# Two-layer transformer trunk with global attention, neighbourhood attention and MLPs

A Trainium2 kernel in Tile, and a series of changes to it. Each change is traced through the code, then its result is given.

Each fp32 operand of `mm3` is split into a rounded `F32R` high part and a low remainder, and `mm3` accumulates three TensorE products per contraction step in a PSUM bank. Weights stream through the `wring` pool: `wload` fills a `raw` tile by DMA and splits it into a `wh` and a `wl` tile, two slots per tag. In `attn1`, `project` returns generators that trace key, query and value projections piece by piece between the softmax steps of the running head pair. `down` sums MLP products into `y` tiles, and for the last layer `closing` normalises each token tile and, for all but tile 9, defers its second part to the next tile. Semaphores follow from tracked reads and writes of tiles; slots are granted at a tile's first write, in code order within a tag.

## The inputs

The reference program's inputs, by name, type and shape:

~~~text
x: float32 [1, 1024, 1024]
c: float32 [1, 1024]
ctx: float32 [1, 256, 1024]
c_ctx: float32 [1024]
ada_w: float32 [2, 1024, 6144]
ada_b: float32 [2, 6144]
ln1_g: float32 [2, 1024]
ln1_b: float32 [2, 1024]
ln2_g: float32 [2, 1024]
ln2_b: float32 [2, 1024]
mlp_w1: float32 [2, 1024, 4096]
mlp_w2: float32 [2, 4096, 1024]
mla_w_dq: float32 [1, 1024, 512]
mla_q_norm: float32 [1, 512]
mla_w_uq: float32 [1, 512, 1536]
mla_w_dkv: float32 [1, 1024, 320]
mla_kv_norm: float32 [1, 256]
mla_w_ukv: float32 [1, 256, 2048]
mla_w_o: float32 [1, 1024, 1024]
na_w_qkv: float32 [1, 1024, 3072]
na_b_qkv: float32 [1, 3072]
na_rpb: float32 [1, 16, 15, 31]
na_w_o: float32 [1, 1024, 1024]
gqa_w_qkv: float32 [0, 1024, 1536]
gqa_q_norm: float32 [0, 128]
gqa_k_norm: float32 [0, 128]
gqa_w_o: float32 [0, 1024, 1024]
~~~

## The kernel

This version passes the check below. Parts that the changes do not touch are left out, as marked.

~~~python
import math
from contextlib import ExitStack
import numpy as np
import concourse.bass as bass
import concourse.tile as tile
from concourse import mybir
from concourse.masks import make_identity
F32 = mybir.dt.float32
F32R = mybir.dt.float32r
AF = mybir.ActivationFunctionType
ALU = mybir.AluOpType
AX = mybir.AxisListType.X
PSUM = bass.MemoryType.PSUM
DRAM = bass.MemoryType.DRAM
P = 128
D = 1024
KD = 8
NCTX = 256
NLAT = 1024
NTOK = NCTX + NLAT
GR = [(0, 256), (256, 512), (768, 512)]
ALPHA = math.sqrt(2.0)
LN_EPS = 1e-5
RMS_EPS = 1e-6
H0 = 8
SCALE0 = 192.0 ** -0.5
NFF = 32
NEG = -1e30
def grp_of(t):
    for g, (o, n) in enumerate(GR):
        if o <= t * P < o + n:
            return g, t * P - o
    raise ValueError(t)
class Trunk:
    def __init__(self, tc, ins, out):
        self.tc = tc
        self.nc = tc.nc
        self.a = ins
        self.out = out
    def f(self, ap):
        return ap.bitcast(F32)
    def split_ps(self, hi, lo, ps):
        nc = self.nc
        nc.scalar.copy(hi, ps)
        nc.vector.tensor_tensor(lo, ps, self.f(hi), op=ALU.subtract)
    def split_sb(self, hi, lo, src, hi_eng="act", lo_eng="pool"):
        nc = self.nc
        h = nc.scalar.copy(hi, src) if hi_eng == "act" else nc.vector.tensor_copy(hi, src)
        e = nc.gpsimd if lo_eng == "pool" else nc.vector
        return h, e.tensor_tensor(lo, src, self.f(hi), op=ALU.subtract)
    def mm3(self, out, ah, al, bh, bl, first, last, more=False):
        mm = self.nc.tensor.matmul
        mm(out, lhsT=ah, rhs=bh, start=first, stop=False, skip_group_check=more)
        mm(out, lhsT=ah, rhs=bl, start=False, stop=False, skip_group_check=more)
        return mm(out, lhsT=al, rhs=bh, start=False, stop=last, skip_group_check=more)
    def after(self, f, *ins):
        with ExitStack() as es:
            for i in ins:
                es.enter_context(self.tc.issue_after(i.ins))
            return f()
    def setup(self, es):
        nc, tc, a = self.nc, self.tc, self.a
        cp = es.enter_context(tc.tile_pool(name="const", bufs=1))
        self.cp = cp
        edge = es.enter_context(tc.tile_pool(name="edge", bufs=1, side="right"))
        nc.vector.memset(edge.tile([P, 56], F32, name="edge"), 0.0)
        self.dp = es.enter_context(tc.tile_pool(name="dram", bufs=1, space=DRAM))
        self.wp = es.enter_context(tc.tile_pool(name="wring", bufs=1))
        self.psp = es.enter_context(tc.tile_pool(name="psum", bufs=1, space=PSUM))
        cv = cp.tile([P, KD, 2], F32, name="cv")
        nc.scalar.dma_start(cv, a["cvec"])
        self.ident = cp.tile([P, P], F32, name="ident")
        make_identity(nc, self.ident)
        self.expo = cp.tile([P, 1], F32, name="expo")
        nc.vector.memset(self.expo, -0.5)
        self.sT = cp.tile([P, KD, 32], F32, name="sT")
        nc.vector.memset(self.sT, 0.0)
        e = cp.tile([P, KD, 2], F32, name="cve")
# ... lines 79 to 82 left out
        self.mc = [[cp.tile([P, 16, 2], F32, name=f"mc{l}{g}") for g in range(3)] for l in range(2)]
        self.hs = [[cp.tile([P, 2, KD], F32, name=f"hs{i}{v}") for v in range(2 if i != 2 else 1)] for i in range(3)]
        self.grow = [[self.dp.tile([2, D], F32, name=f"grow{l}{i}") for i in range(2)] for l in range(2)]
    def consts(self):
        nc, cp, a = self.nc, self.cp, self.a
        self.cols = cp.tile([P, 4, 2, KD], F32, name="cols")
        nc.sync.dma_start(self.cols, a["lncols"])
        self.bcol = cp.tile([P, 24], F32, name="bcol")
        nc.sync.dma_start(self.bcol, a["bqkv"])
        self.bqs = cp.tile([P, 8], F32, name="bqs")
        nc.vector.tensor_scalar(self.bqs, self.bcol[:, 0:8], 0.125, None, op0=ALU.mult)
    def bank(self, tag, name, shape=(P, 512)):
        return self.psp.tile(list(shape), F32, tag=tag, bufs=2 if tag == "t" else 3, name=name)
    def wload(self, src, shape, nm, hi_eng="act", lo_eng="pool"):
        raw = self.wp.tile(shape, F32, tag="raw", bufs=3, name=f"raw{nm}")
        self.nc.sync.dma_start(raw, src)
        h = self.wp.tile(shape, F32R, tag="wh", bufs=2, name=f"wh{nm}")
        lo = self.wp.tile(shape, F32R, tag="wl", bufs=2, name=f"wl{nm}")
        self.split_sb(h, lo, raw, hi_eng, lo_eng)
        return h, lo
    def mods(self, pool, l, g, early=None):
# ... lines 104 to 106 left out
        if first:
            bias = pool.tile([P, 2, 512], F32, tag="adab", bufs=1, name="adab00")
            nc.scalar.dma_start(bias[0:64], a["adab0"])
        def step(k, hv=0):
# ... lines 111 to 120 left out
            else:
                w = pool.tile([P, 2048], F32, tag="adaw", bufs=2, name=f"adaw{l}{g}{k}")
# ... lines 123 to 127 left out
        def fin(hv=0):
# ... lines 129 to 132 left out
            else:
                both = pool.tile([P, 2, 512], F32, tag="adab", bufs=1, name=f"adab{l}{g}")
# ... lines 135 to 180 left out
    def rope(self, pool, out, src, t, nh):
# ... lines 182 to 185 left out
        t1 = pool.tile([P, nh, 64], F32, tag="rp1", bufs=2, name="rp1")
        t2 = pool.tile([P, nh, 64], F32, tag="rp2", bufs=2, name="rp2")
# ... lines 188 to 194 left out
    def rstd(self, out, in_, mul, eps):
        nc = self.nc
        nc.vector.tensor_scalar(out, in_, mul, eps, op0=ALU.mult, op1=ALU.add)
        nc.gpsimd.tensor_tensor(out, out, self.expo, op=ALU.pow)
    def p1(self, es):
        nc, tc, a = self.nc, self.tc, self.a
        ckp = es.enter_context(tc.tile_pool(name="ckp", bufs=1, side="right"))
        self.ck = [[ckp.tile([P, 3, n], F32R, name=f"ck{g}{b}") for b in range(2)] for g, (o, n) in enumerate(GR)]
        with ExitStack() as q:
            cqp = q.enter_context(tc.tile_pool(name="cqp", bufs=1, reuse_waits="tile"))
            self.rc = cqp.tile([P, 8, 64], F32, name="rc")
            self.rs = cqp.tile([P, 8, 64], F32, name="rs")
            qn = cqp.tile([P, 512], F32, name="qn")
            kn = cqp.tile([P, 256], F32, name="kn")
            ap = q.enter_context(tc.tile_pool(name="adap", bufs=1))
            def early(i, hv):
                if hv == 0:
                    return cqp.tile([P, 2, 2, 512], F32, tag=f"cq{1 + i // 2}{i % 2}", bufs=1, name=f"adawe{i}")
                return ap.tile([P, 2, 2, 512], F32, tag="adaw", bufs=2, name=f"adawf{i}")
# ... lines 214 to 216 left out
            self.cq = [[cqp.tile([P, 4, n], F32R, tag=f"cq{g}{b}", bufs=1, name=f"cq{g}{b}") for b in range(2)]
                       for g, (o, n) in enumerate(GR)]
            with ExitStack() as s:
                wp = s.enter_context(tc.tile_pool(name="wdq", bufs=1))
                xrs = []
                def load_x(sg):
                    xr = wp.tile([P, KD, 256], F32, tag="xr", bufs=2, name=f"xr{sg}")
                    nc.sync.dma_start(xr, a["xT"][sg])
                    xrs.append(xr)
                load_x(0)
                wq = []
                for k in range(KD):
                    w = self.wp.tile([P, 832], F32, tag="raw", bufs=3, name=f"wr{k}")
                    ld = nc.sync.dma_start(w, a["wdqkv"][k])
                    h = wp.tile([P, 832], F32R, name=f"wdh{k}")
                    lo = wp.tile([P, 832], F32R, name=f"wdl{k}")
# ... lines 233 to 237 left out
                def later():
                    nc.sync.dma_start(self.rc, a["ropec"])
                    nc.sync.dma_start(self.rs, a["ropes"])
                    nc.sync.dma_start(qn, a["qnorm"].partition_broadcast(P))
                    nc.sync.dma_start(kn, a["kvnorm"].partition_broadcast(P))
                    self.consts()
                self.after(later, ld)
                for sg in range(5):
# ... lines 246 to 253 left out
                    for k in range(KD):
                        nc.vector.tensor_scalar(xr[:, k, :], xr[:, k, :], self.mc[0][0][:, 8 + k, v:v + 1],
                                                self.mc[0][0][:, k, v:v + 1], op0=ALU.mult, op1=ALU.add)
                        h = wp.tile([P, 256], F32R, tag="hh", bufs=9, name=f"hh{sg}{k}")
                        lo = wp.tile([P, 256], F32R, tag="hl", bufs=9, name=f"hl{sg}{k}")
# ... lines 259 to 261 left out
                    for tt in range(2):
# ... lines 263 to 272 left out
                        cqn = wp.tile([P, 4, P], F32, tag="cqn", bufs=2, name=f"cqn{t}")
                        sq = cqn.rearrange("p a b -> p (a b)")
                        st = self.cp.tile([P, 4], F32, tag="st", bufs=3, name=f"st{t}")
# ... lines 276 to 282 left out
                        ckn = wp.tile([P, 384], F32, tag="ckn", bufs=2, name=f"ckn{t}")
# ... lines 284 to 288 left out
                        else:
                            kp = wp.tile([P, 1, 64], F32, tag="kp", bufs=1, name=f"kp{t}")
# ... lines 291 to 304 left out
    def p1b(self):
        nc, tc, a = self.nc, self.tc, self.a
        self.qd = [[self.dp.tile([P, 2, n], F32, name=f"qd{h}_{g}") for g, (o, n) in enumerate(GR)]
                   for h in range(H0)]
        self.qs = [[self.dp.tile([P, n], F32, name=f"qs{h}_{g}") for g, (o, n) in enumerate(GR)]
                   for h in range(H0)]
        with tc.tile_pool(name="p1b", bufs=1, reuse_waits="tile") as sp:
            def pe(hg):
                h, lo = self.wload(a["wuqp"][hg], [P, 4, 256], f"p{hg}")
                for g, (o, n) in enumerate(GR):
                    qr = []
                    for i in range(n // P):
# ... lines 317 to 322 left out
                        r = sp.tile([P, 4, 2, 64], F32, tag="qr", bufs=8, name=f"qr{hg}{t}")
                        if g == 0:
                            nc.scalar.copy(r[:, :, 0, :], pp.rearrange("p (a b) -> p a b", b=64))
                        else:
                            x = sp.tile([P, 4, 64], F32, tag="qx", bufs=2, name=f"qx{hg}{t}")
# ... lines 328 to 331 left out
                    for hh in range(4):
# ... lines 333 to 335 left out
                        st = sp.tile([P, 512], F32R, tag="qst", bufs=2, name=f"qst{hg}{g}{hh}")
# ... lines 337 to 341 left out
            def nope(pr):
                h, lo = self.wload(a["wuqn"][pr], [P, 4, 256], f"n{pr}")
                for h2 in range(2):
                    hs = slice(h2 * P, (h2 + 1) * P)
                    for g, (o, n) in enumerate(GR):
# ... lines 347 to 350 left out
                        st = sp.tile([P, 2, 512], F32R, tag="qn", bufs=3, name=f"qnn{pr}{h2}{g}")
# ... lines 352 to 359 left out
    def attn0(self):
        nc, tc, a = self.nc, self.tc, self.a
        self.od = [self.dp.tile([P, H0, 256], F32, name=f"od{i}") for i in range(5)]
        with ExitStack() as es:
            ap, v0, kp, qp, sp, v1 = (es.enter_context(tc.tile_pool(name=n, bufs=1, reuse_waits="tile"))
                                      for n in ("at0a", "at0v", "at0k", "at0q", "at0", "at0w"))
            def proj(pr):
                wh, wl = self.wload(a["wukv"][pr], [P, 2, 512], f"kv{pr}")
                ks, vs = [[None] * 3, [None] * 3], [None] * 10
                def key(h2, g):
                    n = GR[g][1]
                    hs = slice(h2 * P, (h2 + 1) * P)
                    kh = kp.tile([P, n], F32R, tag=f"kh{g}", bufs=2, name=f"kh{pr}{h2}{g}")
                    kl = kp.tile([P, n], F32R, tag=f"kl{g}", bufs=2, name=f"kl{pr}{h2}{g}")
# ... lines 374 to 379 left out
                def val(t):
                    g, off = grp_of(t)
                    vp = v1 if pr % 2 else v0
                    vh = vp.tile([P, 256], F32R, tag="vh", bufs=10, name=f"vh{pr}{t}")
                    vl = vp.tile([P, 256], F32R, tag="vl", bufs=10, name=f"vl{pr}{t}")
# ... lines 385 to 395 left out
            def load_q(h, g):
                n = GR[g][1]
                q = qp.tile([P, 2, 512], F32R, tag="q", bufs=4, name=f"q{h}{g}")
                nc.sync.dma_start(self.f(q[:, :, 0:n]), self.qd[h][g])
                s = qp.tile([P, 512], F32R, tag="qs", bufs=4, name=f"qs{h}{g}")
                nc.sync.dma_start(self.f(s[:, 0:n]), self.qs[h][g])
                return q, s
            def softmax(h, t, q, kt, gks):
# ... lines 404 to 406 left out
                st = sp.tile([P, 6], F32, tag="st", bufs=8, name=f"st{h}{t}")
                p = sp.tile([P, NTOK], F32, tag="p", bufs=5, name=f"p{h}{t}")
# ... lines 409 to 428 left out
            def pv(h, h2, pair, ps_, nb, vs):
                po = self.bank("u", f"po{h}{pair}", (P, 256))
                hs = slice(h2 * P, (h2 + 1) * P)
                for b in range(0, nb, 2):
# ... lines 433 to 437 left out
                    th = sp.tile([P, 2, 256], F32R, tag="th", bufs=6, name=f"th{h}{pair}{b}")
                    tl = sp.tile([P, 2, 256], F32R, tag="tl", bufs=6, name=f"tl{h}{pair}{b}")
# ... lines 440 to 443 left out
                o = sp.tile([P, 256], F32, tag="o", bufs=2, name=f"o{h}{pair}")
# ... lines 445 to 450 left out
            for h in range(H0):
# ... lines 452 to 463 left out
                for pair in range(5):
                    pl = [softmax(h, t, qs_[grp_of(t)[0]], ks[h2], [0] if pair == 0 else [0, 1, 2])
                          for t in (pair * 2, pair * 2 + 1)]
                    if pend is not None:
                        pv(*pend)
                    pend = (h, h2, pair, pl, 2 if pair == 0 else 10, vs)
                    want = total * (h2 * 5 + pair + 1) // 9
                    if h2 == 0 and pair == 3:
                        want = max(want, 3)
                    while todo and done < want:
                        self.after(todo.pop(0), self.mark)
                        done += 1
                    if h >= 1 and extra:
                        self.after(extra.pop(0), self.mark)
            pv(*pend)
    def bcast(self, pool, src, nm, tag=None):
        t = pool.tile([P, D], F32, tag=tag or nm, bufs=1, name=nm)
        self.nc.sync.dma_start(t, src.partition_broadcast(P))
        return t
    def normalise(self, pool, t, z, xh, halves=None, parts=1):
        nc = self.nc
        st = self.cp.tile([P, 2, 6], F32, tag="bn", bufs=2, name=f"bn{t}")
        for i in range(2):
            if halves is not None:
                halves(i)
            nc.vector.bn_stats(st[:, i, :], z[:, i * 512:(i + 1) * 512])
        mv = self.cp.tile([P, 4], F32, tag="mv", bufs=2, name=f"mv{t}")
# ... lines 491 to 493 left out
        for c in range(0, D, D // parts):
            nc.scalar.activation(xh[:, c:c + D // parts], z[:, c:c + D // parts], AF.Identity, scale=mv[:, 2:3],
                                 bias=mv[:, 3:4])
    def to_hT(self, pool, tag, xhs, pair, hs, nm):
        nc = self.nc
        g, off = grp_of(pair * 2)
        hT = self.hT_tiles(g, pair, nm)
        for k2 in range(KD // 2):
            pt = self.bank("t", f"ht{nm}{pair}{k2}", (P, 2, 256))
# ... lines 503 to 506 left out
            for c in range(2):
                k = k2 * 2 + c
                tmp = pool.tile([P, tag[1]], F32, tag=tag[0], bufs=3, name=f"htmp{nm}{pair}{k}")[:, 0:256]
                nc.scalar.activation(tmp, pt[:, c, :], AF.Identity, scale=hs[:, 0, k:k + 1], bias=hs[:, 1, k:k + 1])
                h, lo = hT[k]
                self.split_sb(h[:, off:off + 256], lo[:, off:off + 256], tmp, hi_eng="dve", lo_eng="pool" if k % 2 else "dve")
    def to_hF(self, xhs, pair, hs, nm):
        nc = self.nc
        g, off = grp_of(pair * 2)
        if g not in self.hf:
            self.hf[g] = self.hfp.tile([P, KD, GR[g][1]], F32, name=f"hf{nm}{g}")
        for k2 in range(KD // 2):
            pt = self.bank("t", f"ht{nm}{pair}{k2}", (P, 2, 256))
            for c in range(2):
                for i in range(2):
                    k = k2 * 2 + c
                    nc.tensor.transpose(pt[:, c, i * P:(i + 1) * P], xhs[i][:, k * P:(k + 1) * P], self.ident)
            for c in range(2):
                k = k2 * 2 + c
                nc.scalar.activation(self.hf[g][:, k, off:off + 256], pt[:, c, :], AF.Identity,
                                     scale=hs[:, 0, k:k + 1], bias=hs[:, 1, k:k + 1])
    def hT_tiles(self, g, pair, nm):
        n = GR[g][1]
        key = (nm, g)
        pool = self.hp0 if g == 0 else self.hp
        if key not in self.hT:
            self.hT[key] = [tuple(pool.tile([P, n], F32R, tag=f"hT{g}_{k}_{b}", bufs=1, name=f"hT{nm}{g}{k}{b}")
                                  for b in range(2)) for k in range(KD)]
        return self.hT[key]
    def wo(self, l, w_dram, resid, hsi, nm, pools=None):
        nc, tc, a = self.nc, self.tc, self.a
        pairs = list(range(5)) if l == 0 else list(range(1, 5))
        self.x1 = {}
        with ExitStack() as es:
            def pool(n):
                return es.enter_context(tc.tile_pool(name=f"{n}{l}", bufs=1, reuse_waits="tile"))
            wp, op, *gp = pools or (pool("wow"), pool("woo"))
            sp = pool("wo")
            gp = gp[0] if gp else sp
            w = []
            def load_w(k):
                wr = self.wp.tile([P, D], F32, tag="raw", bufs=3, name=f"wor{l}{k}")
                nc.sync.dma_start(wr, w_dram[k * P:(k + 1) * P, :])
                h = wp.tile([P, D], F32R, name=f"woh{l}{k}")
                lo = wp.tile([P, D], F32R, name=f"wol{l}{k}")
                self.split_sb(h, lo, wr, lo_eng="pool" if k % 2 else "dve")
                w.append((h, lo))
            def load_o(t):
                pair, i = divmod(t, 2)
                o = self.wp.tile([P, KD, P], F32, tag="raw", bufs=3, name=f"or{l}{t}")
                nc.sync.dma_start(o, self.od[pair][:, :, i * P:(i + 1) * P])
                oh = op.tile([P, KD, P], F32R, tag="oh", bufs=2, name=f"oh{l}{t}")
                ol = op.tile([P, KD, P], F32R, tag="ol", bufs=2, name=f"ol{l}{t}")
                self.split_sb(oh, ol, o, lo_eng="dve")
                return oh, ol
            gates, os_, xs_ = {}, {}, {}
            def load_x(t):
                tag, n = ("xr", 4) if l == 0 else (f"x{t // 2 % 2}", 2)
                x = sp.tile([P, D], F32, tag=tag, bufs=n, name=f"xr{l}{t}")
                nc.sync.dma_start(x, resid(t))
                if l == 1:
                    nc.gpsimd.tensor_tensor(x, x, lg, op=ALU.mult)
                    nc.vector.tensor_tensor(x, x, lb, op=ALU.add)
                return x
# ... lines 571 to 580 left out
            def mm(t, o, pys, k):
                for n in range(2):
                    ns = slice(n * 512, (n + 1) * 512)
                    self.mm3(pys[n], o[0][:, k, :], o[1][:, k, :], w[k][0][:, ns], w[k][1][:, ns],
                             k == 0, k == KD - 1)
            def banks(t):
                return [self.bank("ud"[n], f"py{l}{t}{n}") for n in range(2)]
            for pair in pairs:
# ... lines 589 to 592 left out
                for i in range(2):
# ... lines 594 to 601 left out
                    for n in range(2):
                        ns = slice(n * 512, (n + 1) * 512)
                        ty = sp.tile([P, 512], F32, tag="ty", bufs=1, name=f"ty{l}{t}{n}")
# ... lines 605 to 608 left out
                    self.x1[t] = self.dp.tile([P, D], F32, name=f"x1d{l}{t}")
# ... lines 610 to 613 left out
    def mlp(self, l, first, nm2, hpools=None):
        for _ in self.upg:
            pass
        first.close()
        self.down(l, nm2, hpools)
    def up(self, l, first, front, late):
        nc, tc, a = self.nc, self.tc, self.a
        A, B, T, raws = {}, {}, {}, {}
        NP = NFF // 2
# ... lines 623 to 625 left out
        def blocks(g, names):
            for i, n in enumerate(names):
                blk[n] = self.hf[g][:, i % 2 * 4:i % 2 * 4 + 4]
        def opnd(p, n, tags=None):
            tags = tags or [early.get(n + b, n + b) for b in "hl"]
            A[n] = [(self.up_pool if t in "u0u1u2" else p).tile([P, 4, 512], F32R, tag=t, bufs=1, name=f"{n}{b}{l}")
                    for b, t in zip("hl", tags)]
        def split(n):
            for j in range(0, 4, 2):
                self.split_sb(A[n][0][:, j:j + 2], A[n][1][:, j:j + 2], blk[n][:, j:j + 2], lo_eng="dve")
        def comb(o, x, y, op):
            for j in range(0, 4, 2):
                nc.vector.tensor_tensor(blk[o][:, j:j + 2], blk[x][:, j:j + 2], blk[y][:, j:j + 2], op=op)
        def load(fp, i):
            f = 2 * fp + i
            r = self.wp.tile([P, KD, P], F32, tag="raw", bufs=3, name=f"w1r{l}{f}")
            nc.sync.dma_start(r, a["w1"][l, f])
            raws[fp, i] = r
        def pair(ring, fp, n):
            p, tags = (self.wp, ("wh", "wl")) if ring == "w" else (self.ws, ("th", "tl"))
            return [p.tile([P, KD, P], F32R, tag=t, bufs=2, name=f"{t}{l}{fp}{n}") for t in tags]
        def halves(fp, names, h, lo):
            for i, n in enumerate(names):
                B[fp, n] = (h[:, 4 * i:4 * i + 4], lo[:, 4 * i:4 * i + 4])
        def X(fp, ring="w", eng="pool"):
            h, lo = pair(ring, fp, "x")
            self.split_sb(h, lo, raws[fp, 0], lo_eng=eng)
            halves(fp, ("11", "21"), h, lo)
        def Y(fp, ring="w", eng="pool"):
            h, lo = pair(ring, fp, "y")
            s = slice(0, 8) if l == 0 or fp in plain else slice(4, 8)
            self.split_sb(h[:, s], lo[:, s], raws[fp, 1][:, s], lo_eng=eng)
            halves(fp, ("12", "22"), h, lo)
        def Ta(fp, eng="pool"):
            t = T[fp] = tp.tile([P, KD, P], F32, tag="ta", bufs=1, name=f"ta{l}{fp}")
            r0, r1 = raws[fp, 0], raws[fp, 1]
            nc.vector.tensor_tensor(t[:, 0:4], r1[:, 0:4], r0[:, 0:4], op=ALU.subtract)
            nc.vector.tensor_tensor(t[:, 4:8], r1[:, 4:8], t[:, 0:4], op=ALU.subtract)
            h, lo = pair("s", fp, "a")
            self.split_sb(h, lo, t, lo_eng=eng)
            halves(fp, ("T1", "T2"), h, lo)
        def Tb(fp, eng="pool"):
            t = T.pop(fp)
            r0, r1 = raws[fp, 0], raws[fp, 1]
            nc.vector.tensor_tensor(t[:, 0:4], r1[:, 4:8], r1[:, 0:4], op=ALU.subtract)
            nc.vector.tensor_tensor(t[:, 4:8], r0[:, 4:8], t[:, 4:8], op=ALU.subtract)
            h, lo = pair("s", fp, "b")
            self.split_sb(h, lo, t, lo_eng=eng)
            halves(fp, ("T3", "T4"), h, lo)
        def prod(ps, w, x, first, last):
            for k in range(4):
                self.mm3(ps, w[0][:, k, :], w[1][:, k, :], x[0][:, k, :], x[1][:, k, :],
                         first and k == 0, k == 3, not first)
        def put(u, f, g):
            self.put = nc.scalar.copy(u[:, 0], self.f(u[:, 1]))
            nc.vector.tensor_tensor(u[:, 1], self.f(u[:, 1]), self.f(u[:, 0]), op=ALU.subtract)
            nc.scalar.dma_start(self.ud[f][g], self.f(u))
        def out_tile(n, nm_):
            return ep.tile([P, 2, 512], F32R, tag="uhl", bufs=6, name=f"uhl{nm_}")[:, :, 0:n]
        def from_ps(ps, f, g, u, act=False):
            r = self.f(u[:, 1])
            nc.scalar.activation(r, ps, AF.Relu)
            if act:
                nc.scalar.activation(r, r, AF.Square)
            else:
                nc.vector.scalar_tensor_tensor(r, ps, 0.0, r, op0=ALU.max, op1=ALU.mult)
            put(u, f, g)
        def from_sb(ps, x, f, g, nm_):
            u = out_tile(512, nm_)
            r = self.f(u[:, 1])
            nc.vector.tensor_tensor(r, ps, x, op=ALU.add)
            nc.scalar.activation(r, r, AF.Relu)
            nc.scalar.activation(r, r, AF.Square)
            put(u, f, g)
        blocks(1, ("A11", "A12", "S2", "S4"))
        if l == 0:
            hc = [first.tile([P, KD, 256], F32R, name=f"hc{i}") for i in range(2)]
# ... lines 703 to 719 left out
        with ExitStack() as es:
            ap = es.enter_context(tc.tile_pool(name=f"ma{l}", bufs=1, reuse_waits="tile", side="right" if l else "left"))
            for n in (("px", "S3", "A21", "A22", "S2", "S1", "ev") if l else
                      ("S2", "S1h", "ev", "A21", "A22", "S1", "px")):
                if n == "px":
                    px = ap.tile([P, 512], F32, name=f"p1x{l}")
                elif n == "ev":
                    ev = [ap.tile([P, 4, 512], F32R, tag=t, bufs=1, name=f"ev{l}{t}") for t in ("S4h", "S4l")]
# ... lines 728 to 730 left out
            tp = es.enter_context(tc.tile_pool(name=f"mT{l}", bufs=1, reuse_waits="tile", side="right" if l else "left"))
# ... lines 732 to 739 left out
            def ev_tile(n):
                turn[0] += 1
                return ev[turn[0] % 4][:, :, 0:n]
# ... lines 743 to 754 left out
            def half(fp, n, x):
                q = self.bank("ud"[turns[0] % 2], f"pl{l}{fp}{n}{x}")
                turns[0] += 1
                for i in range(2):
                    prod(q, B[fp, ("11", "21", "12", "22")[2 * n + i]], A[f"A{x}{i + 1}"], i == 0, i == 1)
                from_ps(q, 2 * fp + n, x, ev_tile(512), True)
# ... lines 761 to 795 left out
            ep = es.enter_context(tc.tile_pool(name=f"me{l}", bufs=1, reuse_waits="tile"))
            def ctx(fp, n):
                if l == 0:
                    context(fp, n, out_tile(256, f"x{fp}{n}"))
            def x2(fp, eng="pool"):
                X(fp, eng=eng)
            for fp in range(len(plain), NP):
# ... lines 803 to 809 left out
                def step():
                    if todo:
                        todo.pop(0)()
                pa, pb, pc = (self.bank("ud"[fp % 2], f"s{x}{l}{fp}") for x in "abc")
                def sb(n):
                    return ep.tile([P, 512], F32, tag=n, bufs=1, name=f"{n}{l}{fp}")
# ... lines 816 to 846 left out
    def down(self, l, nm2, hpools):
# ... lines 848 to 851 left out
        with ExitStack() as es:
            def pool(n, st=es, **kw):
                return st.enter_context(tc.tile_pool(name=f"{n}{l}", bufs=1, reuse_waits="tile", **kw))
# ... lines 855 to 860 left out
            y = {t: yp.tile([P, D], F32, name=f"y{l}{t}") for p in (pairs[::-1] if l else pairs) for t in (2 * p, 2 * p + 1)}
            gates, aff = {}, []
            def gate(v):
                if v not in gates:
                    gates[v] = self.after(lambda: self.bcast(ep, self.grow[l][1][v], f"g2{l}{v}", f"row{v}"), self.loaded)
                return gates[v]
            def weights(bi, fs):
                ws = []
                for i, f in enumerate(fs):
                    wr = self.wp.tile([P, D], F32, tag="raw", bufs=3, name=f"w2r{l}{f}")
                    nc.sync.dma_start(wr, a["mlp_w2"][l, f * P:(f + 1) * P, :])
                    if l == 1 and bi == len(sizes) - 1:
                        nc.gpsimd.tensor_tensor(wr, wr, gate(0), op=ALU.mult)
                    p, tags, n = (xp, ("xh", "xl"), 4) if bi % 2 else ((self.wp, ("wh", "wl"), 2) if i % 2 else
                                                                      (self.ws, ("th", "tl"), 2))
                    h, lo = (p.tile([P, D], F32R, tag=t, bufs=n, name=f"w2{t}{l}{f}") for t in tags)
                    self.split_sb(h, lo, wr)
                    ws.append((h, lo))
                return ws
            def residual(t):
                if not aff:
                    for n in ("ln1_g", "ln1_b"):
                        x = self.bcast(rp, a[n][l], f"{n}{l}", f"row{len(aff)}")
                        nc.vector.tensor_scalar(x, x, ALPHA, None, op0=ALU.mult)
                        aff.append(x)
                x = ep.tile([P, D], F32, tag="xr", bufs=2, name=f"xa{l}{t}")
                nc.sync.dma_start(x, self.x1[t])
                nc.gpsimd.tensor_tensor(x, x, aff[0], op=ALU.mult)
                nc.gpsimd.tensor_tensor(x, x, aff[1], op=ALU.add)
                self.x1[t] = self.dp.tile([P, D], F32, name=f"x1e{l}{t}")
                nc.scalar.dma_start(self.x1[t], x)
            def prep(t, v):
                x = ep.tile([P, D], F32, tag="xr", bufs=2, name=f"xq{l}{t}")
                nc.sync.dma_start(x, self.x1[t])
                nc.gpsimd.tensor_tensor(y[t], y[t], gate(v), op=ALU.mult)
                nc.vector.tensor_tensor(y[t], y[t], x, op=ALU.add)
            fin, ring = [], [0]
            rest = []
            def closing(t, product):
                if not fin:
                    for n in "gb":
                        fin.append(self.after(lambda: self.bcast(ep, a[f"ln2_{n}"][l], f"ln2{n}{l}", f"row{len(fin) + 1}"),
# ... lines 903 to 905 left out
                mv = self.cp.tile([P, 4], F32, tag="mv", bufs=2, name=f"mv{l}m{t}")
                st = self.cp.tile([P, 2, 6], F32, tag="bn", bufs=2, name=f"bn{l}m{t}")
                for n in range(2):
# ... lines 909 to 912 left out
                    else:
                        m = nc.vector.tensor_tensor_reduce(z[:, ns], py, z[:, ns], scale=1.0, scalar=0.0, op0=ALU.add,
                                                           op1=ALU.add, accum_out=st[:, n, 0:1])
                    if n == 0 and rest:
                        self.after(rest.pop(), m)
                hs = [slice(0, 512), slice(512, D)]
                if t == 9:
                    nc.vector.bn_aggr(mv[:, 0:2], st)
                    self.rstd(mv[:, 2:3], mv[:, 1:2], 1.0, LN_EPS)
                    for c in hs:
                        nc.vector.scalar_tensor_tensor(z[:, c], z[:, c], mv[:, 0:1], fin[0][:, c],
                                                       op0=ALU.subtract, op1=ALU.mult)
                    for c in hs:
                        nc.vector.scalar_tensor_tensor(z[:, c], z[:, c], mv[:, 2:3], fin[1][:, c],
                                                       op0=ALU.mult, op1=ALU.add)
# ... lines 928 to 930 left out
                sq = ep.tile([P, D], F32, tag="sq", bufs=1, name=f"sq{t}")
                nc.scalar.activation(sq, z, AF.Square, bias=mv[:, 0:1], accum_out=mv[:, 1:2])
                def second():
                    x, o = hs
                    self.rstd(mv[:, 2:3], mv[:, 1:2], 1.0 / D, LN_EPS)
                    nc.vector.scalar_tensor_tensor(z[:, x], z[:, x], mv[:, 0:1], fin[0][:, x], op0=ALU.add, op1=ALU.mult)
                    nc.vector.tensor_tensor(mv[:, 3:4], mv[:, 0:1], mv[:, 2:3], op=ALU.mult)
                    nc.scalar.activation(z[:, o], z[:, o], AF.Identity, scale=mv[:, 2:3], bias=mv[:, 3:4])
                    nc.vector.scalar_tensor_tensor(z[:, x], z[:, x], mv[:, 2:3], fin[1][:, x], op0=ALU.mult, op1=ALU.add)
                    nc.gpsimd.tensor_tensor(z[:, o], z[:, o], fin[0][:, o], op=ALU.mult)
                    nc.gpsimd.tensor_tensor(z[:, o], z[:, o], fin[1][:, o], op=ALU.add)
                    nc.scalar.dma_start(dst, z)
                rest.append(second)
            def load(bi, fs, p):
                g, off = grp_of(2 * p)
                u = self.up_pool.tile([P, 4, 2, 256], F32R, tag=f"u{ring[0] % 3}", bufs=1, name=f"ub{l}{bi}{p}")
                ring[0] += 1
                for i, f in enumerate(fs):
                    self.loaded = nc.sync.dma_start(self.f(u[:, i]), self.ud[f][g][:, :, off:off + 256])
                return u
            def products(bi, t, i, u, w2, n):
                ns = slice(n * 512, (n + 1) * 512)
                sl = slice(i * P, (i + 1) * P)
                py = self.bank("ud"[n], f"py{l}{bi}{t}{n}")
                for c, (wh, wl) in enumerate(w2):
                    self.mm3(py, u[:, c, 0, sl], u[:, c, 1, sl], wh[:, ns], wl[:, ns], c == 0, c == len(w2) - 1)
                return py, ns
# ... lines 958 to 965 left out
            for bi, fs in enumerate(blocks):
# ... lines 967 to 972 left out
                for p in pairs:
                    v = 1 if p == 0 else 0
                    u = us.pop(p) if p in us else load(bi, fs, p)
                    for i in range(2):
                        t = 2 * p + i
                        if final and l == 1:
                            closing(t, lambda n: products(bi, t, i, u, w2, n))
                            continue
                        if final:
                            pys = [products(bi, t, i, u, w2, n) for n in range(2)]
                            def half(n, t=t, pys=pys):
                                py, ns = pys[n]
                                ty = ep.tile([P, 512], F32, tag="r", bufs=2, name=f"ty{l}{t}{n}")
                                nc.vector.tensor_tensor(ty, py, gates[v][:, ns], op=ALU.mult)
                                nc.gpsimd.tensor_tensor(y[t][:, ns], y[t][:, ns], ty, op=ALU.add)
                            self.normalise(ep, f"{l}m{t}", y[t], y[t], half)
                            if t >= 2:
                                self.x2[t] = self.dp.tile([P, D], F32, name=f"x2d{t}")
                                nc.scalar.dma_start(self.x2[t], y[t])
                            if i == 1:
                                self.to_hT(ep, ("htmp", 256), [y[t - 1], y[t]], p, self.hs[1][v], nm2)
                            continue
                        for n in range(2):
# ... lines 996 to 1000 left out
                        if bi == len(blocks) - 2:
                            prep(t, v)
                    if nw is None and not final:
                        nw = self.after(lambda: weights(bi + 1, blocks[bi + 1]), self.put)
                    if 1 <= bi < len(blocks) - 2 and order:
                        self.after(lambda: residual(order.pop(0)), self.loaded, self.mark)
                w2 = nw
    def attn1(self, nm, last):
        nc, tc, a = self.nc, self.tc, self.a
        self.od = [None] + [self.dp.tile([P, KD, 256], F32, name=f"oe{i}") for i in range(1, 5)]
        hf = (slice(0, 64), slice(64, 128))
        with ExitStack() as es:
            sp, qp, k1, k0, v0, v1 = (es.enter_context(tc.tile_pool(name=n, bufs=1, reuse_waits="tile"))
                                      for n in ("at1", "at1q", "at1k", "at1j", "at1v", "at1w"))
            kp, vp = (k0, k1), (v0, v1)
            def project(p):
                ws, qS = {}, {}
                kS = kp[p % 2].tile([P, 2, NTOK], F32R, tag="kS", bufs=1, name=f"kS{p}")
                vS = vp[p % 2].tile([P, 10, 2, P], F32R, tag="vS", bufs=1, name=f"vS{p}")
                def mm(s, g):
                    n = GR[g][1]
                    if s not in ws:
                        ws[s] = self.wload(a["nqkv"][s, p], [P, KD, P], f"n{p}{s}")
                    pj = self.bank("u", f"nj{p}{s}{g}")
                    hT = self.hT[(nm, g)]
                    wh, wl = ws[s]
                    for k in range(KD):
                        if k in (2, 4, 6):
                            yield
                        self.mm3(pj[:, 0:n], wh[:, k, :], wl[:, k, :], hT[k][0], hT[k][1], k == 0, k == KD - 1)
                    tmp = sp.tile([P, 512], F32, tag="jt", bufs=2, name=f"njt{p}{s}{g}")
                    scale, bias = (0.125, self.bqs[:, p:p + 1]) if s == 0 else (1.0, self.bcol[:, s * 8 + p:s * 8 + p + 1])
                    def put(o, d):
                        nc.scalar.activation(o, pj[d, 0:n], AF.Identity, scale=scale, bias=bias[d, :])
                    put(tmp[:, 0:n], slice(0, P))
                    return tmp[:, 0:n], put
                def query(g):
                    x, put = yield from mm(0, g)
                    q = qp.tile([P, 2, 2, 512], F32R, tag="qS", bufs=3, name=f"qS{p}{g}")
# ... lines 1040 to 1042 left out
                    for b in range(2):
                        d, e = hf[b], hf[1 - b]
                        nc.gpsimd.tensor_tensor(q[d, b, 1, :], x[d, :], self.f(q[d, b, 0, :]), op=ALU.subtract)
                        nc.scalar.copy(q[e, b, 1, :], self.f(q[d, b, 0, :]))
                        nc.vector.tensor_copy(q[e, b, 0, :], self.f(q[d, b, 1, :]))
                    qS[g] = q
                def key(g):
                    o, n = GR[g]
                    x, put = yield from mm(1, g)
                    for b in range(2):
                        put(kS[hf[b], b, o:o + n], hf[b])
                    for b in range(2):
                        d, e = hf[b], hf[1 - b]
                        nc.gpsimd.tensor_tensor(kS[e, b, o:o + n], x[d, :], self.f(kS[d, b, o:o + n]),
                                                op=ALU.subtract)
                def val(g):
                    o, n = GR[g]
                    x, _ = yield from mm(2, g)
# ... lines 1061 to 1067 left out
                    nc.scalar.copy(vh, src)
                    nc.vector.tensor_tensor(vS[:, t0:t0 + m, :, 64:128], src, self.f(vh), op=ALU.subtract)
                early = [(key, 0), (key, 1), (query, 1), (key, 2), (val, 0)]
                late = [(val, 1), (val, 2)]
                def pieces(order):
                    for f, g in order:
                        yield from f(g)
                        yield
                return (qS, kS, vS), pieces(early), (pieces(late), pieces([(query, 2)]))
            def load_bias(p, b):
                gm = sp.tile([P, 896], F32, tag="gm", bufs=2, name=f"gm{p}{b}")
                nc.sync.dma_start(gm, a["rpbx"][p * 2 + b])
                return gm
            def lat(j):
                return list(range(max(j - 1, 0), min(j + 1, 7) + 1))
            def slot(i, j):
                return (i - (0 if j < 4 else 3)) * 2 + j % 4
            def softmax(p, b, j, qS, kS, sc, i, gm):
                q = qS[1 + j // 4]
                ql = slice((j % 4) * P, (j % 4 + 1) * P)
                ks = lat(j)
                nl = len(ks) * P
                o = NCTX + ks[0] * P
                mm = nc.tensor.matmul
                st = sp.tile([P, 6], F32, tag="st", bufs=8, name=f"nst{p}{b}{j}")
                pp = sp.tile([P, 640], F32, tag="pp", bufs=4, name=f"pp{p}{b}{j}")
# ... lines 1094 to 1097 left out
                go = 384 if j == 0 else (640 if j == 7 else 0)
                nc.vector.tensor_tensor_reduce(pp[:, 256:256 + nl], sl[:, 0:nl], gm[:, go:go + nl], scale=1.0,
                                               scalar=-3e38, op0=ALU.add, op1=ALU.max, accum_out=st[:, 0:1])
                nc.vector.tensor_scalar(pp[:, 0:256], sc[:, i, :], 1.0, None, op0=ALU.mult, op1=ALU.max,
                                        accum_out=st[:, 1:2])
                nc.vector.tensor_reduce(st[:, 2:3], st[:, 0:2], axis=AX, op=ALU.max, negate=True)
                n = 256 + nl
                nc.scalar.activation(pp[:, 0:n], pp[:, 0:n], AF.Exp, bias=st[:, 2:3], accum_out=st[:, 3:4])
                nc.vector.reciprocal(st[:, 4:5], st[:, 3:4])
                if p == 7 and j % 2:
                    nc.gpsimd.tensor_tensor(pp[:, 0:n], pp[:, 0:n], st[:, 4:5].broadcast_to([P, n]), op=ALU.mult)
                else:
                    nc.vector.tensor_scalar(pp[:, 0:n], pp[:, 0:n], st[:, 4:5], None, op0=ALU.mult)
                return pp
            def scores(p, half, b, pi, cur, gm):
                qS, kS, vS = cur
                sc = self.bank("d", f"sc{p}{half}{b}{pi}", (P, 2, 256))
                return [softmax(p, b, half * 4 + pi * 2 + i, qS, kS, sc, i, gm) for i in range(2)]
            acc = {}
            def fill():
                def step():
                    while todo and next(todo[0], 0) == 0:
                        todo.pop(0)
                self.after(step, self.mark)
            def transposes(p, half, b, pi, pps):
                nm_ = f"{p}{half}{b}"
                if pi == 0:
                    acc["tc"] = [sp.tile([P, 2, 512], F32R, tag=f"tc{x}", bufs=1, name=f"tc{nm_}{x}")
                                 for x in range(2)]
                    acc["tl"] = [sp.tile([P, 12, P], F32R, tag=f"tl{x}", bufs=1, name=f"tl{nm_}{x}")
# ... lines 1128 to 1133 left out
                fill()
                csl = slice(pi * 256, (pi + 1) * 256)
                self.split_ps(tc_[0][:, :, csl], tc_[1][:, :, csl], pt.rearrange("p c i q -> p c (i q)"))
                for i in range(2):
# ... lines 1138 to 1148 left out
            def values(p, half, b, cur, ot):
# ... lines 1150 to 1167 left out
                to = sp.tile([P, 512], F32, tag="jt", bufs=2, name=f"nto{nm_}")
# ... lines 1169 to 1173 left out
            def drain():
                for _ in todo.pop(0):
                    pass
# ... lines 1177 to 1180 left out
            def finish(p, half, b, pi, pps, cur, late):
                transposes(p, half, b, pi, pps)
                if pi == 1:
                    if half == 0 and b == 0 and todo and todo[0] is late[0]:
                        drain()
                    if b == 0:
                        ots[half] = sp.tile([P, 512], F32, tag="ot", bufs=1, name=f"not{p}{half}")
# ... lines 1188 to 1212 left out
    def run(self, es):
# ... lines 1214 to 1218 left out
        def pool(st, name, **kw):
            return st.enter_context(tc.tile_pool(name=name, bufs=1, reuse_waits="tile", **kw))
        self.hT = {}
        h, w = ExitStack(), ExitStack()
        def hpools():
            self.hp = pool(h, "hT", side="right")
            self.hp0 = pool(h, "hT0", side="right")
        def front(l):
            self.ud = [[self.dp.tile([P, 2, n], F32, name=f"ud{l}_{f}_{g}") for g, (o, n) in enumerate(GR)]
                       for f in range(NFF)]
            st, m, f = ExitStack(), ExitStack(), ExitStack()
            first = pool(m, "mA0", side="right") if l == 0 else None
            def late():
                self.ws = pool(st, f"ws{l}")
                self.up_pool = pool(st, f"mu{l}")
# ... lines 1234 to 1244 left out
        def last():
            h.close()
            box.extend(pool(w, n, side="right") for n in ("wow1", "woo1", "wog1"))
# ... lines 1248 to 1253 left out
def layout(i):
# ... lines 1255 to 1294 left out
    def index(kts, j):
        kr = np.tile(qr, len(kts))
# ... lines 1297 to 1308 left out
def kernel(**inputs):
# ... lines 1310 to 1314 left out
    aps = {k: nc.dram_tensor("in_" + k, v.shape, F32, kind="ExternalInput").ap() for k, v in arrays.items()}
    out = nc.dram_tensor("out_0", (NLAT, D), F32, kind="ExternalOutput").ap()
# ... lines 1317 to 1324 left out
~~~

## The check

Each version is built for the chip and then run in the instruction-level simulator with its race detector on. The run must end, and the outputs must be finite and agree with the reference within bounds. A version can fail by a data race (a PSUM bank conflict among them), a semaphore race, a deadlock, NaN or inf, wrong values, a read of memory that it has not written, or a refusal by the build. The simulator fills memory that was never written with NaN and refuses most reads of bytes that still belong to an earlier tile. Tile gives a tile its slot at its first write; tiles of one tag take their slots in the order in which the code first writes them, while other ready work may be reordered; a deadlock over slots is found when the kernel is built.

## Change 1, to the kernel above

~~~diff
--- before.py
+++ after.py
@@ -507,9 +507,10 @@
             for c in range(2):
                 k = k2 * 2 + c
                 tmp = pool.tile([P, tag[1]], F32, tag=tag[0], bufs=3, name=f"htmp{nm}{pair}{k}")[:, 0:256]
-                nc.scalar.activation(tmp, pt[:, c, :], AF.Identity, scale=hs[:, 0, k:k + 1], bias=hs[:, 1, k:k + 1])
-                h, lo = hT[k]
-                self.split_sb(h[:, off:off + 256], lo[:, off:off + 256], tmp, hi_eng="dve", lo_eng="pool" if k % 2 else "dve")
+                h, lo = (x[:, off:off + 256] for x in hT[k])
+                for o in (h, tmp):
+                    nc.scalar.activation(o, pt[:, c, :], AF.Identity, scale=hs[:, 0, k:k + 1], bias=hs[:, 1, k:k + 1])
+                (nc.gpsimd if k % 2 else nc.vector).tensor_tensor(lo, tmp, self.f(h), op=ALU.subtract)
     def to_hF(self, xhs, pair, hs, nm):
         nc = self.nc
         g, off = grp_of(pair * 2)
@@ -931,7 +932,7 @@
                 sq = ep.tile([P, D], F32, tag="sq", bufs=1, name=f"sq{t}")
                 nc.scalar.activation(sq, z, AF.Square, bias=mv[:, 0:1], accum_out=mv[:, 1:2])
                 def second():
-                    x, o = hs
+                    x, o = hs if t < 8 else (slice(0, 768), slice(768, D))
                     self.rstd(mv[:, 2:3], mv[:, 1:2], 1.0 / D, LN_EPS)
                     nc.vector.scalar_tensor_tensor(z[:, x], z[:, x], mv[:, 0:1], fin[0][:, x], op0=ALU.add, op1=ALU.mult)
                     nc.vector.tensor_tensor(mv[:, 3:4], mv[:, 0:1], mv[:, 2:3], op=ALU.mult)
~~~

The change has `to_hT` write both `h` and `tmp` by ScalarE activations from `pt`, with one subtraction for `lo`, and makes `second` split its columns at 768 rather than 512 once `t` is 8 or more. Two things are to be checked: whether `h` and `tmp` hold the same affine result before `lo` is formed, and whether the slices `x` and `o` cover each column of `z` exactly once.

`pt` comes from `self.bank("t", ..., (P, 2, 256))`, 2 x 256 x 4 bytes, one 2 KiB bank. The loop `for o in (h, tmp)` issues two ScalarE activations on the same `pt[:, c, :]` with the same `scale` and `bias` columns of `hs`. The Trainium skill (ScalarE: Activation LUTs) gives out = func(scale * in + bias), computed in fp32. `tmp` keeps that value as `F32` and `h` keeps it as `F32R`, so `tmp` minus `self.f(h)` is exactly what the narrower store lost. The subtraction reads both tiles, which orders it after both activations; for odd `k` GpSimd touches only SBUF tiles.

`second` closes over the `t` of its own `closing` call, so deferring it does not change its slices. They are 512 + 512 columns, or 768 + 256, both 1024 = `D` without overlap. Columns in `x` become (z + mv0) * fin[0], then times mv2 plus fin[1]. Columns in `o` become z * mv2 + mv0 * mv2, then times fin[0] plus fin[1]. Both are the same formula, applied once per column before the store of `z`.

Verdict: it passes the check.

Result: the version passed the check.

## Change 2, to the kernel above

~~~diff
--- before.py
+++ after.py
@@ -931,7 +931,7 @@
                 sq = ep.tile([P, D], F32, tag="sq", bufs=1, name=f"sq{t}")
                 nc.scalar.activation(sq, z, AF.Square, bias=mv[:, 0:1], accum_out=mv[:, 1:2])
                 def second():
-                    x, o = hs
+                    x, o = hs if t < 8 else (slice(0, 768), slice(768, D))
                     self.rstd(mv[:, 2:3], mv[:, 1:2], 1.0 / D, LN_EPS)
                     nc.vector.scalar_tensor_tensor(z[:, x], z[:, x], mv[:, 0:1], fin[0][:, x], op0=ALU.add, op1=ALU.mult)
                     nc.vector.tensor_tensor(mv[:, 3:4], mv[:, 0:1], mv[:, 2:3], op=ALU.mult)
@@ -1031,6 +1031,9 @@
                     tmp = sp.tile([P, 512], F32, tag="jt", bufs=2, name=f"njt{p}{s}{g}")
                     scale, bias = (0.125, self.bqs[:, p:p + 1]) if s == 0 else (1.0, self.bcol[:, s * 8 + p:s * 8 + p + 1])
                     def put(o, d):
+                        if p == 0:
+                            nc.vector.tensor_copy(o, tmp[d, 0:n])
+                            return
                         nc.scalar.activation(o, pj[d, 0:n], AF.Identity, scale=scale, bias=bias[d, :])
                     put(tmp[:, 0:n], slice(0, P))
                     return tmp[:, 0:n], put
@@ -1069,6 +1072,9 @@
                     nc.vector.tensor_tensor(vS[:, t0:t0 + m, :, 64:128], src, self.f(vh), op=ALU.subtract)
                 early = [(key, 0), (key, 1), (query, 1), (key, 2), (val, 0)]
                 late = [(val, 1), (val, 2)]
+                if p == 0:
+                    early = [(key, 0), (key, 1), (query, 1), (val, 0), (val, 1), (key, 2)]
+                    late = [(val, 2)]
                 def pieces(order):
                     for f, g in order:
                         yield from f(g)
~~~

The change moves the column split in `second` to 768 for `t` of 8 or more, makes `put` copy from `tmp` when `p == 0`, and reorders that pass's `early` and `late` pieces. Two things are to be checked: whether `tmp` holds the projection from `pj` before `put` reads it, and whether each `wh`/`wl` pair in `ws` keeps its slot until its last matmul.

With `p == 0`, `put(tmp[:, 0:n], slice(0, P))` copies `tmp` onto itself, and no instruction moves `pj` into it. That read of unwritten bytes is a fault, but it belongs to the simulated run. Slots are settled when the kernel is built, so the second place is met first.

`wload` takes `wh` and `wl` from tags with `bufs=2`. `(key, 0)` loads the key pair and `(query, 1)` the query pair: both slots are taken. `(val, 0)` comes next, finds `2` missing from `ws` and asks for a third pair. The key pair still has a reader in `(key, 2)`, now last in `early`. The query pair has one in `(query, 2)`, alone in the last generator returned.

Those readers write a `pj` of tag `"u"`, whose tiles are first written in code order, so `(val, 0)` must write its `pj` before them. Its first matmul needs the third `wh`. The third `wh` waits for a slot, the slot for `(key, 2)` or `(query, 2)`, they for `(val, 0)`, and `(val, 0)` for the third `wh`. The circle is closed.

Verdict: it deadlocks.

Result: the version deadlocked.

~~~text
DeadlockException: Deadlock detected!
Tile whn02_16059 (needed by I-16061, InstTensorCopy from kernel.py::48) is waiting for a slot of tag 'wh' of pool 'wring' (bufs=2); all of that tag's slots are held by whn00_16017, whn01_15949.
Tile rawn12_16726 (needed by I-16727, InstDMACopy from kernel.py::98) is waiting for a slot of tag 'raw' of pool 'wring' (bufs=3); all of that tag's slots are held by rawn02_16057, rawn10_16538, rawn11_16356.
Tile gm10_16837 (needed by I-16838, InstDMACopy from kernel.py::1085) is waiting for a slot of tag 'gm' of pool 'at1' (bufs=2); all of that tag's slots are held by gm00_16162, gm01_16164.
Tile tc0010_16423 (needed by I-16438, InstTensorCopy from kernel.py::44) is waiting for a slot of tag 'tc0' of pool 'at1' (bufs=1); all of that tag's slots are held by tc0000_16233.
[cut]
~~~

## Change 3, to the kernel above

~~~diff
--- before.py
+++ after.py
@@ -1031,6 +1031,9 @@
                     tmp = sp.tile([P, 512], F32, tag="jt", bufs=2, name=f"njt{p}{s}{g}")
                     scale, bias = (0.125, self.bqs[:, p:p + 1]) if s == 0 else (1.0, self.bcol[:, s * 8 + p:s * 8 + p + 1])
                     def put(o, d):
+                        if p == 0:
+                            nc.vector.tensor_copy(o, tmp[d, 0:n])
+                            return
                         nc.scalar.activation(o, pj[d, 0:n], AF.Identity, scale=scale, bias=bias[d, :])
                     put(tmp[:, 0:n], slice(0, P))
                     return tmp[:, 0:n], put
~~~

The change makes `put`, for `p == 0`, copy from `tmp` with VectorE in place of the ScalarE activation that reads `pj`. Two things are to be checked: whether every element of `tmp` that `put` reads has been written earlier from `pj`, and whether the `kS` halves that `key` fills through `put` carry the bias and match the `x` used in the subtraction.

`mm` fills `tmp` in one place, `put(tmp[:, 0:n], slice(0, P))`. For `p == 0` this call runs `nc.vector.tensor_copy(o, tmp[d, 0:n])` with `o` being `tmp[:, 0:n]` and `d` all 128 rows, so source and destination are the same elements. The 8 x 3 = 24 matmuls have summed into `pj`, yet nothing reads `pj`. `early` begins with `(key, 0)`, so the first such copy has `s = 1`, `g = 0` and `n = 256`. `tmp` is a fresh tile of tag `"jt"`, and this copy is its first write, the one that gives it a slot. The same instruction reads the slot, whose bytes are still those of whatever held the range earlier. The check refuses that read.

The two later calls in `key` copy rows 0:64 and 64:128 of this same `tmp`, which is also `x`, so the halves of `kS` would match `x` up to `F32R` rounding. The bias enters only through the activation that the early `return` skips. A chip would likewise hold neither projection nor bias in `kS`.

Verdict: it reads memory that it has not written, or goes out of bounds.

Result: the version read memory that it had not written, or went out of bounds.

~~~text
RuntimeError: Attempt to read data for sbuf tensor njt010_15978 (id: 1858) accessed memory that's potentially conflicting with
  - w2th028_14852 (line 876, 
~~~

## Change 4, to the kernel above

~~~diff
--- before.py
+++ after.py
@@ -1019,8 +1019,9 @@
                 vS = vp[p % 2].tile([P, 10, 2, P], F32R, tag="vS", bufs=1, name=f"vS{p}")
                 def mm(s, g):
                     n = GR[g][1]
-                    if s not in ws:
-                        ws[s] = self.wload(a["nqkv"][s, p], [P, KD, P], f"n{p}{s}")
+                    again = p == 0 and (s, g) == (2, 2)
+                    if s not in ws or again:
+                        ws[s] = self.wload(a["nqkv"][s, p], [P, KD, P], f"n{p}{s}{int(again)}")
                     pj = self.bank("u", f"nj{p}{s}{g}")
                     hT = self.hT[(nm, g)]
                     wh, wl = ws[s]
@@ -1069,6 +1070,9 @@
                     nc.vector.tensor_tensor(vS[:, t0:t0 + m, :, 64:128], src, self.f(vh), op=ALU.subtract)
                 early = [(key, 0), (key, 1), (query, 1), (key, 2), (val, 0)]
                 late = [(val, 1), (val, 2)]
+                if p == 0:
+                    early = [(val, 0), (val, 1), (key, 0), (key, 1), (query, 1), (key, 2)]
+                    late = [(val, 2)]
                 def pieces(order):
                     for f, g in order:
                         yield from f(g)
~~~

The change puts the value projections of groups 0 and 1 first when `p == 0`, and loads the value weights a second time for group 2. Two things are to be checked: whether every `wh`/`wl` pair held in `ws` keeps its slot through its last matmul, `(query, 2)` included, and whether all of `vS` is written before `values` reads it.

Tags `wh` and `wl` have `bufs=2`, so at most two pairs can have readers ahead. For `p == 0` the first load is the value pair, read by `(val, 0)` and `(val, 1)`; the second is the key pair. `again` is true only for `(2, 2)`, so the first value pair has no reader after `(val, 1)`, and its slot passes to the query pair at `(query, 1)`. `(key, 2)` ends `early` and is the key pair's last reader; the second value load, at `(val, 2)`, takes that slot. The query pair keeps the other through `(query, 2)`. Each load follows, in code order, the last matmul of the pair it replaces, and `wh, wl = ws[s]` binds after the reload from the same `a["nqkv"][s, p]`.

`vS` has 10 blocks of 128 tokens; `GR` gives groups of 2, 4 and 4. `early` now traces `(val, 0)` and `(val, 1)`, 6 blocks, and `late[0]` traces `(val, 2)`, 4 blocks. At half 0, `b == 0`, `finish` calls `drain()` on `late[0]`, if that still heads `todo`, before it makes `ots[half]`, the output tile for `values`.

Verdict: it passes the check.

Result: the version passed the check.

## Change 5, on top of change 4

~~~diff
--- before.py
+++ after.py
@@ -507,9 +507,10 @@
             for c in range(2):
                 k = k2 * 2 + c
                 tmp = pool.tile([P, tag[1]], F32, tag=tag[0], bufs=3, name=f"htmp{nm}{pair}{k}")[:, 0:256]
-                nc.scalar.activation(tmp, pt[:, c, :], AF.Identity, scale=hs[:, 0, k:k + 1], bias=hs[:, 1, k:k + 1])
-                h, lo = hT[k]
-                self.split_sb(h[:, off:off + 256], lo[:, off:off + 256], tmp, hi_eng="dve", lo_eng="pool" if k % 2 else "dve")
+                h, lo = (x[:, off:off + 256] for x in hT[k])
+                for o in (h, tmp):
+                    nc.scalar.activation(o, pt[:, c, :], AF.Identity, scale=hs[:, 0, k:k + 1], bias=hs[:, 1, k:k + 1])
+                (nc.gpsimd if k % 2 else nc.vector).tensor_tensor(lo, tmp, self.f(h), op=ALU.subtract)
     def to_hF(self, xhs, pair, hs, nm):
         nc = self.nc
         g, off = grp_of(pair * 2)
@@ -1032,6 +1033,9 @@
                     tmp = sp.tile([P, 512], F32, tag="jt", bufs=2, name=f"njt{p}{s}{g}")
                     scale, bias = (0.125, self.bqs[:, p:p + 1]) if s == 0 else (1.0, self.bcol[:, s * 8 + p:s * 8 + p + 1])
                     def put(o, d):
+                        if p == 0:
+                            nc.vector.tensor_copy(o, tmp[d, 0:n])
+                            return
                         nc.scalar.activation(o, pj[d, 0:n], AF.Identity, scale=scale, bias=bias[d, :])
                     put(tmp[:, 0:n], slice(0, P))
                     return tmp[:, 0:n], put
~~~

The change has `to_hT` write `h` and `tmp` by ScalarE activations from `pt`, and makes `put` copy from `tmp` on VectorE when `p == 0`. Two things are to be checked: whether `h` and `tmp` agree before the subtraction that forms `lo`, and whether `tmp` has received the scaled and biased `pj` before `put` reads it.

In `to_hT` both activations read the same `pt[:, c, :]` on ScalarE with the same `hs` columns for scale and bias. `h` stores the result as `F32R` and `tmp` as `F32`. The `tensor_tensor` for `lo` reads both, so it is ordered after both writes, and `lo` is the remainder of the `F32R` store. This place holds.

In `mm`, the only call that fills `tmp` is `put(tmp[:, 0:n], slice(0, P))`. With `p == 0`, `put` now executes `nc.vector.tensor_copy(o, tmp[d, 0:n])`, where `o` is `tmp[:, 0:n]` and `d` is `slice(0, P)`: 128 rows and `n` columns copied onto themselves. The activation that reads `pj` and applies `scale` and `bias` stands after the `return`.

In the version it starts from, `early` for `p == 0` begins with `(val, 0)`, so the first `tmp` has `s = 2`, `g = 0`, `n = 256`. This copy is that tile's first write and at once a read of it. Nothing has written those 256 columns as `tmp`; they still belong to an earlier holder of the bytes, and the simulator refuses the read.

Verdict: it reads memory that it has not written, or goes out of bounds.

Result: the version read memory that it had not written, or went out of bounds.

~~~text
RuntimeError: Attempt to read data for sbuf tensor njt020_15978 (id: 1858) accessed memory that's potentially conflicting with
  - w2th028_14852 (line 877, 
~~~

## Change 6, on top of change 1

~~~diff
--- before.py
+++ after.py
@@ -932,7 +932,7 @@
                 sq = ep.tile([P, D], F32, tag="sq", bufs=1, name=f"sq{t}")
                 nc.scalar.activation(sq, z, AF.Square, bias=mv[:, 0:1], accum_out=mv[:, 1:2])
                 def second():
-                    x, o = hs if t < 8 else (slice(0, 768), slice(768, D))
+                    x, o = hs
                     self.rstd(mv[:, 2:3], mv[:, 1:2], 1.0 / D, LN_EPS)
                     nc.vector.scalar_tensor_tensor(z[:, x], z[:, x], mv[:, 0:1], fin[0][:, x], op0=ALU.add, op1=ALU.mult)
                     nc.vector.tensor_tensor(mv[:, 3:4], mv[:, 0:1], mv[:, 2:3], op=ALU.mult)
~~~

The change returns `second` to the two 512-column slices in `hs` for every `t`, and leaves the rewritten `to_hT` in place. Two things are to be checked: whether `x` and `o` together have every column of `z` normalised once before the store to `dst`, and whether the activations in `to_hT` finish writing `h` and `tmp` from `pt` before `lo` is computed.

`hs` is `[slice(0, 512), slice(512, D)]` with `D = 1024`, so `x` and `o` are 512 columns each, without gap or overlap. Columns in `x` get two VectorE steps: (z + mv0) * fin[0], then times mv2 plus fin[1]. Columns in `o` get the ScalarE step z * mv2 + mv3, with mv3 = mv0 * mv2 written just before, then two GpSimd steps, times fin[0] and plus fin[1]. Both end at (z + mv0) * mv2 * fin[0] + fin[1]. `nc.scalar.dma_start(dst, z)` is traced last and reads the whole of `z`, so it depends on the last writer of each half.

In `to_hT` each `k` takes a `tmp` from a tag with `bufs=3`, and `h` and `lo` are the columns `off:off + 256` of `hT[k]`. Two ScalarE activations fill `h` and `tmp` from one `pt` plane with one scale and one bias. `lo` is formed by VectorE for even `k` and GpSimd for odd `k`, reading both tiles. Those two tracked reads make it wait for the completion of both activations, and all three operands lie in SBUF, which GpSimd can reach.

Verdict: it passes the check.

Result: the version passed the check.

## Change 7, to the kernel above

~~~diff
--- before.py
+++ after.py
@@ -1031,6 +1031,9 @@
                     tmp = sp.tile([P, 512], F32, tag="jt", bufs=2, name=f"njt{p}{s}{g}")
                     scale, bias = (0.125, self.bqs[:, p:p + 1]) if s == 0 else (1.0, self.bcol[:, s * 8 + p:s * 8 + p + 1])
                     def put(o, d):
+                        if p == 0:
+                            nc.vector.tensor_copy(o, tmp[d, 0:n])
+                            return
                         nc.scalar.activation(o, pj[d, 0:n], AF.Identity, scale=scale, bias=bias[d, :])
                     put(tmp[:, 0:n], slice(0, P))
                     return tmp[:, 0:n], put
@@ -1069,6 +1072,9 @@
                     nc.vector.tensor_tensor(vS[:, t0:t0 + m, :, 64:128], src, self.f(vh), op=ALU.subtract)
                 early = [(key, 0), (key, 1), (query, 1), (key, 2), (val, 0)]
                 late = [(val, 1), (val, 2)]
+                if p == 0:
+                    early = [(val, 0), (val, 1), (key, 0), (key, 1), (query, 1), (key, 2)]
+                    late = [(val, 2)]
                 def pieces(order):
                     for f, g in order:
                         yield from f(g)
~~~

The change makes `put` copy from `tmp` on VectorE when `p == 0`, and for that pass moves two value projections to the front of `early`, leaving `(val, 2)` in `late`. Two things are to be checked: whether the value weights in `ws[2]` still own their `wh`/`wl` slots when `(val, 2)` reads them, and whether `tmp` is written from `pj` before `put` reads it.

`wload` draws `wh` and `wl` from tags with `bufs=2`. With `p == 0`, `(val, 0)` loads the value pair into one slot and `(key, 0)` the key pair into the other. `(query, 1)` finds `0` missing from `ws` and asks for a third pair. The value pair does still own its slot, because `(val, 2)` in `late` will read `ws[2]`. The key pair owns the other, because `(key, 2)` follows `(query, 1)` in `early`.

Both remaining readers write a `pj` of tag `"u"`, and tiles of one tag are first written in code order, so the `pj` of `(query, 1)` must be written before theirs. Its first matmul reads the query `wh`. That `wh` waits for a slot; the slots wait for `(key, 2)` and `(val, 2)`; these wait for `(query, 1)`; it waits for its `wh`. Three live pairs face two slots, and the build stops.

The second place is faulty too: `put(tmp[:, 0:n], slice(0, P))` copies `tmp` onto itself, with no earlier write from `pj`. Only a simulated run would meet that, and the build comes first.

Verdict: it deadlocks.

Result: the version deadlocked.

~~~text
DeadlockException: Deadlock detected!
Tile whn00_16089 (needed by I-16091, InstTensorCopy from kernel.py::48) is waiting for a slot of tag 'wh' of pool 'wring' (bufs=2); all of that tag's slots are held by whn01_16021, whn02_15949.
Tile rawn12_16726 (needed by I-16727, InstDMACopy from kernel.py::98) is waiting for a slot of tag 'raw' of pool 'wring' (bufs=3); all of that tag's slots are held by rawn00_16087, rawn10_16538, rawn11_16356.
Tile gm10_16837 (needed by I-16838, InstDMACopy from kernel.py::1085) is waiting for a slot of tag 'gm' of pool 'at1' (bufs=2); all of that tag's slots are held by gm00_16162, gm01_16164.
Tile tc0010_16423 (needed by I-16438, InstTensorCopy from kernel.py::44) is waiting for a slot of tag 'tc0' of pool 'at1' (bufs=1); all of that tag's slots are held by tc0000_16233.
[cut]
~~~
